# A change to a kernel

A Trainium2 kernel in raw Bass. Each change is traced through the code before it is run; then its result is given, and at the end why.

## The inputs

From the reference program:

~~~python
D_MODEL = 2048
BATCH = 1
SEQ = 256
DEPTH = 1
DEC_BATCH = 8
DEC_SEQ = 8
PAST_LEN = 2048
PAGE_SIZE = 128
ATT_HEADS = 8
HEAD_DIM = 128
D_ATT = ATT_HEADS * HEAD_DIM
D_CONV = D_MODEL - D_ATT
CONV_WIDTH = 3
DIL_PAIRS = ((128, 1), (512, 4), (2048, 16))
ATT_WINDOW = max(w for w, _ in DIL_PAIRS)
BAND_BLOCK = 128
ROPE_THETA = 10000.0
PEER_HEADS = 8
N_SUBKEYS = 128
N_EXPERTS = N_SUBKEYS * N_SUBKEYS
PEER_KEY_DIM = 256
PEER_TOPK = 16
PEER_TOKEN_BLOCK = 128
PLE_DIM = 256
DEEPNORM_ALPHA = (2.0 * DEPTH) ** 0.25
DEEPNORM_BETA = (8.0 * DEPTH) ** -0.25
LN_EPS = 1e-5
kernel_name = "hymba_dilated_conv_peer_decoder_step"
_drawn_inputs = setup_inputs
def setup_inputs(seed: int = 0) -> dict:
    key = jax.random.key(seed)
    ks = jax.random.split(key, 24)
    nrm = lambda k, shape, s: jax.random.normal(k, shape, jnp.float32) * s
    n_buf = min(ATT_WINDOW, PAST_LEN)
    d_in = 3 * D_ATT + 3 * D_CONV
    return {
        "x_prompt": nrm(ks[0], (BATCH, SEQ, D_MODEL), 1.0),
        "x_sample": nrm(ks[1], (DEC_BATCH, DEC_SEQ, D_MODEL), 1.0),
        "state_attn_k": nrm(ks[2], (DEPTH, DEC_BATCH, n_buf, ATT_HEADS, HEAD_DIM), 1.0),
        "state_attn_v": nrm(ks[3], (DEPTH, DEC_BATCH, n_buf, ATT_HEADS, HEAD_DIM), 1.0),
        "state_conv": nrm(ks[4], (DEPTH, DEC_BATCH, CONV_WIDTH - 1, D_CONV), 1.0),
        "p_prompt": nrm(ks[5], (DEPTH, BATCH, SEQ, PLE_DIM), 1.0),
        "p_sample": nrm(ks[6], (DEPTH, DEC_BATCH, DEC_SEQ, PLE_DIM), 1.0),
        "w_in": nrm(ks[7], (DEPTH, D_MODEL, d_in), D_MODEL ** -0.5),
        "w_conv": nrm(ks[8], (DEPTH, CONV_WIDTH, D_CONV), CONV_WIDTH ** -0.5),
        "w_out": nrm(ks[9], (DEPTH, D_MODEL, D_MODEL), D_MODEL ** -0.5 * DEEPNORM_BETA),
        "ln1_g": 1.0 + nrm(ks[10], (DEPTH, D_MODEL), 0.01),
        "ln1_b": nrm(ks[11], (DEPTH, D_MODEL), 0.01),
        "peer_wq": nrm(ks[12], (DEPTH, D_MODEL, PEER_HEADS * PEER_KEY_DIM), D_MODEL ** -0.5),
        "peer_subkeys": nrm(ks[13], (DEPTH, 2, N_SUBKEYS, PEER_KEY_DIM // 2), (PEER_KEY_DIM // 2) ** -0.5),
        "peer_u": nrm(ks[14], (DEPTH, N_EXPERTS, D_MODEL), D_MODEL ** -0.5),
        "peer_v": nrm(ks[15], (DEPTH, N_EXPERTS, D_MODEL), DEEPNORM_BETA),
        "ln2_g": 1.0 + nrm(ks[16], (DEPTH, D_MODEL), 0.01),
        "ln2_b": nrm(ks[17], (DEPTH, D_MODEL), 0.01),
        "ple_gate": nrm(ks[18], (DEPTH, D_MODEL, D_MODEL), D_MODEL ** -0.5),
        "ple_proj": nrm(ks[19], (DEPTH, PLE_DIM, D_MODEL), PLE_DIM ** -0.5),
    }
def setup_inputs(seed=0):
    import zlib
    import numpy as np
    out = dict(_drawn_inputs(seed))
    spreads = {}
    factors = {}
    for name, (base, spread) in spreads.items():
        noise = np.random.default_rng([zlib.crc32(name.encode()), seed]).standard_normal(out[name].shape)
        drawn = base * np.exp(spread * noise) if base else spread * noise
        out[name] = __import__('jax').numpy.asarray(drawn.astype(out[name].dtype))
    for name, factor in factors.items():
        out[name] = (out[name] * factor).astype(out[name].dtype)
    return out
~~~

## The kernel

This version passes the check below. Parts that the changes do not touch are left out, as marked.

~~~python
import concourse.bass as bass
from concourse import mybir
from contextlib import ExitStack
D = 2048
HEADS, DH = 8, 128
DA = HEADS * DH
DC = D - DA
TP, NB, NS = 256, 8, 8
TS = NB * NS
N = TS + TP
PAST = 2048
KT = D // 128
SCALE = float(DH) ** -0.5
ALPHA = 2.0 ** 0.25
EPS = 1e-5
TILES = [(0, TS), (TS, 128), (TS + 128, 128)]
PH, NK, TOPK = 8, 128, 16
NF = 2 * PH
PLE = 256
CW = 512
KP = 4
PPC = KT // KP
GA, RA = 96, 8
OLD = 16 * GA
GB, RB = 128, 4
SCOLS = GA * RA + TS + GB * RB
ZW = 2 + TP + NB * (2 + NS)
Z0 = 2 + TP
NSLOT = 8
PHASES = [("u", 1, 8), ("u", 2, 8), ("v", 1, 8), ("u", 0, 4), ("v", 2, 8), ("v", 0, 4)]
STARTS = [sum(p[2] for p in PHASES[:n]) for n in range(len(PHASES))]
BLOCKS = sum(p[2] for p in PHASES)
def decoder_step(nc, x_p, x_s, st_k, st_v, st_c, p_p, p_s, w_in, w_conv, w_out, ln1_g, ln1_b,
# ... lines 34 to 39 left out
    ALU = mybir.AluOpType
    ACT = mybir.ActivationFunctionType
    AX = mybir.AxisListType.X
    ds = bass.ds
    KB = 1024
# ... lines 45 to 49 left out
    vst = st_v.rearrange("a b n h d -> (a b) n (h d)")
    oks = o_ks.rearrange("a b n h d -> (a b) n (h d)")
    ovs = o_vs.rearrange("a b n h d -> (a b) n (h d)")
# ... lines 53 to 60 left out
    BASE = 16512
    used = []
    def at(name, shape, dt, off):
        used.append(name)
        return nc.alloc_sbuf_tensor_at(name, shape, dt, offset=BASE + off)
# ... lines 66 to 68 left out
    ka = at("keys_old", [GA, RA, DA], f32, 0)
    kb = at("keys_last", [GB, RB, DA], f32, 32 * KB)
# ... lines 71 to 78 left out
    va = at("values_old", [GA, RA, DA], f32, 48 * KB)
    vb = at("values_last", [GB, RB, DA], f32, 80 * KB)
# ... lines 81 to 86 left out
    qkv_s = at("qkv_decode", [TS, 3 * DA], f32, 96 * KB)
    qt = at("q_T", [128, HEADS, N], f32, 108 * KB)
# ... lines 89 to 93 left out
    ppt = at("prompt_probs_T", [128, 2, 3, 128], f32, 147 * KB)
    ktb = at("old_k_T", [128, 2, 512], f32, 128 * KB)
    ssm = at("decode_scores", [64, SCOLS], f32, 132 * KB)
    pta = at("probs_T_old", [GA, RA, 64], f32, 138 * KB)
    ptb = at("probs_T_last", [GB, RB, 64], f32, 140 * KB)
    ptc = at("probs_T_new", [TS, 64], f32, 141 * KB)
    qpad = at("q_padded", [128, HEADS, 64], f32, 142 * KB)
    thi = at("act_T_hi", [128, KT, N], f32r, 152 * KB)
    tlo = at("act_T_lo", [128, KT, N], f32r, 172 * KB)
    yacc = at("expert_sums", [128, 3, D], f32, 152 * KB)
    yhalf = at("expert_sums_half", [TS, D], f32, 176 * KB)
    S0 = 184 * KB
    top = at("top_values", [128, NF, TOPK], f32, S0)
    topi = at("top_keys", [128, NF, TOPK], u32, S0 + 1 * KB)
# ... lines 108 to 115 left out
    def small(name, shape, dt, size):
        n = size
        for s in shape[1:]:
            n *= s
        t = at(name, shape, dt, off[0])
        off[0] += (n + 31) // 32 * 32
        return t
    ident = small("identity", [128, 128], f32, 4)
# ... lines 124 to 127 left out
    mx = small("row_max", [128, 4], f32, 4)
# ... lines 129 to 143 left out
    ms_add = small("decode_mask_add", [64, SCOLS], bf16, 2)
    ms_mul = small("decode_mask_mul", [64, SCOLS], bf16, 2)
    mc_add = small("new_mask_add", [64, NB, TS], bf16, 2)
    mc_mul = small("new_mask_mul", [64, NB, TS], bf16, 2)
# ... lines 148 to 159 left out
    with ctx:
        PS = ctx.enter_context(nc.psum_tensor("psum", [128, 8, 512], f32))
        sem = lambda name: ctx.enter_context(nc.semaphore(name))
# ... lines 163 to 168 left out
        dstep = sem("dve_step")
# ... lines 170 to 174 left out
        s_score, s_neg, s_exp, s_prob = sem("p_scores"), sem("p_negmax"), sem("p_exp"), sem("p_probs")
        s_pT, s_pok, s_pv, s_po = sem("p_probs_T"), sem("p_probs_T_ok"), sem("p_out"), sem("p_out_copied")
        k_in, v_in, v_used = sem("keys_in"), sem("values_in"), sem("values_used")
        q_pad, kT_raw, kT_ok = sem("q_pad_ready"), sem("old_kT_psum"), sem("old_kT_copied")
        d_score, d_neg, d_exp, d_prob = sem("d_scores"), sem("d_negmax"), sem("d_exp"), sem("d_probs")
        d_pT, d_pok = sem("d_probs_T"), sem("d_probs_T_ok")
        att_ok = sem("decode_att_done")
        var_ok, std_ok = sem("ln_var_ready"), sem("ln_std_ready")
        ln_ok = sem("ln_done")
        ln1_in, ln2_in = sem("ln1_in"), sem("ln2_in")
        sc_psum, sc_ok = sem("scores_psum"), sem("scores_copied")
        g_sub, g_exp = sem("gate_logits"), sem("gate_exp")
        g_free, g_token = sem("ring_free"), sem("pool_token_done")
# ... lines 188 to 198 left out
        def rows_of(buf, t):
            return buf[0:TILES[t][1], t, :]
        block = ctx.enter_context(nc.Block())
        @block.sync
        def _(sp):
            copies = [0]
            def copy_part(src, dst, b, j):
                n = (PAST - NS) * DA // 128
                s = src[b, NS:PAST, :] if isinstance(b, int) else src[ds(b, 1), NS:PAST, :].rearrange("a n d -> (a n) d")
                o = dst[b, 0:PAST - NS, :] if isinstance(b, int) else dst[ds(b, 1), 0:PAST - NS, :].rearrange("a n d -> (a n) d")
                s = s.rearrange("n d -> (n d)").rearrange("(p m) -> p m", m=n)
                o = o.rearrange("n d -> (n d)").rearrange("(p m) -> p m", m=n)
                sp.dma_start(o[16 * j:16 * j + 16, :], s[16 * j:16 * j + 16, :]).then_inc(kvcopy, 16)
            def load_piece(view, cols, pc, k):
                slot = k % 2
                if not (isinstance(pc, int) and pc < 2):
                    sp.wait_ge(w_lo_ready, pc - 1)
                sp.dma_start(raw[:, slot, :, :], view[:, k * KP:(k + 1) * KP, cols]).then_inc(w_in_s[slot], 16)
            def load_chunks(view, col0, pc0, pairs, src=None, dst=None, b0=0, peel=False):
                if peel:
                    for h in range(2):
                        for k in range(PPC):
                            load_piece(view, slice(col0 + h * CW, col0 + (h + 1) * CW), pc0 + h * PPC + k, k)
                            copy_part(src, dst, b0, PPC * h + k)
                    col0, pc0, b0, pairs = col0 + 2 * CW, pc0 + 2 * PPC, b0 + 1, pairs - 1
                if pairs == 1:
                    for h in range(2):
                        for k in range(PPC):
                            load_piece(view, slice(col0 + h * CW, col0 + (h + 1) * CW), pc0 + h * PPC + k, k)
                            if src is not None:
                                copy_part(src, dst, b0, PPC * h + k)
                    return
                with sp.Fori(0, pairs) as i:
                    for h in range(2):
                        for k in range(PPC):
                            load_piece(view, ds(i * (2 * CW) + (col0 + h * CW), CW),
                                       i * (2 * PPC) + (pc0 + h * PPC + k), k)
                            if src is not None:
                                copy_part(src, dst, i + b0, PPC * h + k)
            sp.dma_start(ident[:, :], c_ident).then_inc(x_in, 16)
            sp.dma_start(xt[:, 1:3, :], xp_v).then_inc(x_in, 16)
            sp.dma_start(xt[0:TS, 0, :], xs_v).then_inc(x_in, 16)
            sp.dma_start(crow[:, :], st_c.rearrange("a b j d -> (a b j) d")).then_inc(c_in, 16)
            sp.dma_start(subn[:, :, :], subkeys.rearrange("a q k c -> k (a q) c")).then_inc(c_in, 16)
            for dst, src in ((cosb, c_cos), (sinb, c_sin), (mp_add, c_mp_add), (mp_mul, c_mp_mul),
                             (ms_add, c_ms_add), (ms_mul, c_ms_mul), (mc_add, c_mc_add),
                             (mc_mul, c_mc_mul), (iota, c_iota)):
                sp.dma_start(dst[...], src).then_inc(c2_in, 16)
            with nc.allow_non_contiguous_dma(reason="3072 weights, once"):
                sp.dma_start(cw[:, :, :], w_conv.rearrange("a j (f p) -> p (a j) f", p=128)).then_inc(c2_in, 16)
# ... lines 249 to 252 left out
            sp.wait_ge(rope_ok, 1)
            sp.dma_start(okp, qkv_p[:, :, DA:2 * DA]).then_inc(out_s, 16)
            sp.dma_start(ovp, qkv_p[:, :, 2 * DA:3 * DA]).then_inc(out_s, 16)
            for b in range(NB):
                sp.dma_start(oks[b, PAST - NS:PAST, :], qkv_s[b * NS:(b + 1) * NS, DA:2 * DA]).then_inc(out_s, 16)
                sp.dma_start(ovs[b, PAST - NS:PAST, :], qkv_s[b * NS:(b + 1) * NS, 2 * DA:3 * DA]).then_inc(out_s, 16)
            sp.wait_ge(zl_out, 1)
            sp.dma_start(o_cp.rearrange("a b j d -> (a b j) d"), zrows[0:2, :]).then_inc(zrow_s, 16)
            sp.dma_start(o_cs.rearrange("a b j d -> (a b j) d"), zrows[2:2 + 2 * NB, :]).then_inc(zrow_s, 16)
            sp.wait_ge(zrow_s, 32)
            def load_k(b):
                bb = ds(b, 1)
                sp.dma_start(ka[:, :, :], kst[bb, 0:OLD, :].rearrange("a (g r) d -> (a g) r d", r=16)[:, 0:RA, :]).then_inc(k_in, 16)
                sp.dma_start(kb[:, :, :], kst[bb, OLD:PAST, :].rearrange("a (g r) d -> (a g) r d", r=RB)).then_inc(k_in, 16)
            def load_v(b):
                bb = ds(b, 1)
                sp.dma_start(va[:, :, :], vst[bb, 0:OLD, :].rearrange("a (g r) d -> (a g) r d", r=16)[:, 0:RA, :]).then_inc(v_in, 16)
                sp.dma_start(vb[:, :, :], vst[bb, OLD:PAST, :].rearrange("a (g r) d -> (a g) r d", r=RB)).then_inc(v_in, 16)
            load_k(0)
            sp.wait_ge(out_s, 16 * (2 + 2 * NB))
            for j in range(8):
                copy_part(vst, ovs, 2, j)
            sp.wait_ge(s_po, HEADS)
            load_v(0)
            with sp.Fori(1, NB) as b:
                sp.wait_ge(kT_raw, b * 24)
                load_k(b)
                sp.wait_ge(v_used, b)
                load_v(b)
            sp.wait_ge(att_ok, 1)
            sp.dma_start(xt[:, 1:3, :], xp_v).then_inc(x_in, 16)
            sp.dma_start(xt[0:TS, 0, :], xs_v).then_inc(x_in, 16)
            sp.dma_start(ln1[:, 0, :], ln1_g.rearrange("a d -> (a d)").partition_broadcast(128)).then_inc(ln1_in, 16)
            sp.dma_start(ln1[:, 1, :], ln1_b.rearrange("a d -> (a d)").partition_broadcast(128)).then_inc(ln1_in, 16)
            load_chunks(wout_v, 0, 48, 2, kst, oks, 6)
            load_chunks(wq_v, 0, 64, 2, vst, ovs, 0)
            for b in range(3, 8):
                for j in range(8):
                    copy_part(vst, ovs, b, j)
            sp.dma_start(xt[TS:128, 0, :], xt[0:TS, 0, :]).then_inc(pack_in, 16)
            sp.wait_ge(sc_ok, 12)
            sp.dma_start(ln2[:, 0, :], ln2_g.rearrange("a d -> (a d)").partition_broadcast(128)).then_inc(ln2_in, 16)
            sp.dma_start(ln2[:, 1, :], ln2_b.rearrange("a d -> (a d)").partition_broadcast(128)).then_inc(ln2_in, 16)
            sp.wait_ge(pack_rd, 1)
            for n, s in enumerate([k for k, p in zip(STARTS, PHASES) if p[1] == 0]):
                for half in range(2):
                    sp.dma_start(idx_all[half * TS:(half + 1) * TS, s * TOPK:(s + 4) * TOPK],
# ... lines 300 to 315 left out
        def _(pool):
            nc.gpsimd.memset(tok[:, :], 0.0).then_inc(g_token, 1)
            def low(pc, slot):
                pool.wait_ge(w_hi_ready, pc + 1)
                nc.gpsimd.tensor_tensor(wlo[:, slot, :, :], raw[:, slot, :, :],
                                        whi[:, slot, :, :].bitcast(f32), ALU.subtract).then_inc(w_lo_ready, 1)
            def lows(first, count):
                with pool.Fori(0, count // 2) as i:
                    for slot in range(2):
                        low(i * 2 + (first + slot), slot)
# ... lines 326 to 328 left out
            def gathers(k, half, table):
                for j in range(TOPK):
                    if j % 4 == 0:
                        pool.wait_ge(g_token, k * 4 + (j // 4 + 1))
                        pool.wait_ge(idx_st, k + 1)
                        pool.wait_ge(g_free, k * TOPK + (j + 4))
                        nc.gpsimd.tensor_tensor(tok[:, :], tok[:, :], tok[:, :], ALU.add).then_inc(g_token, 1)
                    pool.indirect_dma_start(ring[:, j % NSLOT, :], None, table,
                                            bass.IndirectOffsetOnAxis(idxc[:, half, j:j + 1], 0)).then_inc(g_in[j % NSLOT], 16)
# ... lines 338 to 344 left out
        def _(act):
            A = nc.scalar.activation
            def hi(pc, slot):
                act.wait_ge(w_in_s[slot], (pc - slot) * 8 + 16)
                if not (isinstance(pc, int) and pc < 2):
                    act.wait_ge(w_used, pc - 1)
                A(whi[:, slot, :, :], raw[:, slot, :, :], ACT.Copy).then_inc(w_hi_ready, 1)
            def his(first, count):
                with act.Fori(0, count // 2) as i:
                    for slot in range(2):
                        hi(i * 2 + (first + slot), slot)
            def transposed_hi(use):
                for n in range(12):
                    t, g = divmod(n, 4)
                    c0, r = TILES[t]
                    act.wait_ge(tp_done, use * 12 + n + 1)
                    A(thi[:, 4 * g:4 * g + 4, c0:c0 + r],
                      PS[:, n % 8, :].rearrange("p (a c) -> p a c", a=4)[:, :, 0:r], ACT.Copy).then_inc(th_ready, 1)
            transposed_hi(0)
            act.wait_ge(small_T, 1)
            A(zbuf[:, :, Z0:ZW].rearrange("p f (b j) -> p f b j", b=NB)[:, :, :, 0:2],
              PS[:, 4, 0:128].rearrange("p (f b j) -> p f b j", f=8, b=NB), ACT.Copy).then_inc(small_ok, 1)
            act.wait_ge(small_T, 2)
            A(subT[:, :, :], PS[:, 5, 0:256].rearrange("p (a c) -> p a c", a=2), ACT.Copy).then_inc(small_ok, 1)
            hi(0, 0)
            hi(1, 1)
            his(2, 46)
            act.wait_ge(zl_T, 1)
            act.wait_ge(w_lo_ready, 48)
            A(zrows[:, :], PS[0:2 + 2 * NB, 0:2, :].rearrange("p a c -> p (a c)"), ACT.Copy).then_inc(zl_out, 1)
            act.wait_ge(conv_m, 1)
            A(thi[:, 8:16, TS:N], ubuf[:, :, 0:TP], ACT.Copy).then_inc(conv_hi, 1)
            for b in range(NB):
                A(thi[:, 8:16, b * NS:(b + 1) * NS], ubuf[:, :, Z0 + 10 * b:Z0 + 10 * b + NS], ACT.Copy).then_inc(conv_hi, 1)
            for j in range(16):
                act.wait_ge(qk_T, j + 1)
                dst = (qt, kt_)[j % 2]
                A(dst[:, j // 2, :], PS[:, 2 + j % 6, 0:N], ACT.Copy).then_inc(qk_ok, 1)
            for h in range(HEADS):
                e = h % 2
                act.wait_ge(s_neg, h + 1)
                A(psm[:, e, 0, :], psm[:, e, 0, :], ACT.Exp, bias=nmx[:, e, 0:1], scale=SCALE)
                A(psm[:, e, 1:3, :], psm[:, e, 1:3, :], ACT.Exp, bias=nmx[:, e, 1:2], scale=SCALE).then_inc(s_exp, 1)
                act.wait_ge(s_pT, h + 1)
                A(ppt[:, e, :, :].rearrange("p a c -> p (a c)"), PS[:, 2 + e, 0:384], ACT.Copy).then_inc(s_pok, 1)
            with act.Fori(0, NB) as b:
                for n in range(24):
                    act.wait_ge(kT_raw, b * 24 + (n + 1))
                    w = 4 * (GA if n < 16 else GB)
                    A(ktb[:, n % 2, 0:w], PS[:, 3 + n % 3, 0:w], ACT.Copy).then_inc(kT_ok, 1)
                act.wait_ge(d_neg, b + 1)
                A(ssm[:, :], ssm[:, :], ACT.Exp, bias=nmx[0:64, 0, 0:1], scale=SCALE).then_inc(d_exp, 1)
                act.wait_ge(d_pT, b + 1)
                A(pta[:, :, :].rearrange("p a c -> p (a c)"), PS[0:GA, 6, :], ACT.Copy)
                A(ptb[:, :, :].rearrange("p a c -> p (a c)"), PS[:, 7, 0:256], ACT.Copy)
                A(ptc[:, :], PS[0:TS, 7, 256:320], ACT.Copy).then_inc(d_pok, 1)
            def layer_norm_root(n):
                act.wait_ge(var_ok, n + 1)
                A(std[:, 0:1], vst_[:, :], ACT.Sqrt).then_inc(std_ok, 1)
            act.wait_ge(att_ok, 1)
            his(48, 16)
            for n in range(3):
                layer_norm_root(n)
            transposed_hi(1)
            his(64, 16)
            for n in range(12):
                act.wait_ge(sc_psum, n + 1)
                t, g = divmod(n, 4)
                r = TILES[(1, 2, 0)[t]][1]
                A(sc[0:r, (1, 2, 0)[t], 4 * g:4 * g + 4, :].rearrange("p a c -> p (a c)"),
                  PS[0:r, n % 8, :], ACT.Copy).then_inc(sc_ok, 1)
            for n, t in enumerate((1, 2, 0)):
                r = TILES[t][1]
                act.wait_ge(g_sub, n + 1)
                A(gates[0:r, t, :], gates[0:r, t, :], ACT.Exp).then_inc(g_exp, 1)
            for n, (t, w) in enumerate(((1, 128), (2, 128), (0, 64))):
                act.wait_ge(dots, n + 1)
                A(hdot[:, t, 0:w], hdot[:, t, 0:w], ACT.Gelu).then_inc(gelu_ok, 1)
            for n in range(3, 6):
                layer_norm_root(n)
            transposed_hi(2)
            for t in range(3):
                c0, r = TILES[t]
                act.wait_ge(pT_psum, t + 1)
                A(pT[:, :, c0:c0 + r], PS[:, 4 + t, 0:256].rearrange("p (a c) -> p a c", a=2)[:, :, 0:r], ACT.Copy).then_inc(pT_ok, 1)
            def sigmoids(c, bank):
                act.wait_ge(w_used, c * PPC + 84)
                if not (isinstance(c, int) and c == 0):
                    act.wait_ge(fin_ok, c)
                for t in range(3):
                    r = TILES[t][1]
                    m = A(gsig[0:r, t, :], PS[0:r, bank + t, :], ACT.Sigmoid)
                m.then_inc(sig_ok, 1)
            act.wait_ge(fold_rd, 1)
            for c in range(4):
                for k in range(PPC):
# ... lines 441 to 445 left out
        def _(dve):
            V = nc.vector
            step = [0]
            def link(ins, base=None, inc=True):
                step[0] += 1
                ins.then_inc(dstep, 1)
                dve.wait_ge(dstep, step[0] if base is None else base + step[0])
            def transposed_lo(use):
                for n in range(12):
                    t, g = divmod(n, 4)
                    c0, r = TILES[t]
                    dve.wait_ge(th_ready, use * 12 + n + 1)
                    V.tensor_tensor(tlo[:, 4 * g:4 * g + 4, c0:c0 + r],
                                    PS[:, n % 8, :].rearrange("p (a c) -> p a c", a=4)[:, :, 0:r],
                                    thi[:, 4 * g:4 * g + 4, c0:c0 + r].bitcast(f32), ALU.subtract).then_inc(tl_ready, 1)
            def prompt_out(h):
                e = h % 2
                dve.wait_ge(s_pv, h + 1)
                link(V.tensor_scalar(thi[:, h, TS:N], PS[:, 4 + e, 0:TP], 1.0, None, ALU.mult))
                V.tensor_tensor(tlo[:, h, TS:N], PS[:, 4 + e, 0:TP], thi[:, h, TS:N].bitcast(f32), ALU.subtract).then_inc(s_po, 1)
            V.memset(zbuf[:, :, 0:2], 0.0).then_inc(z_pad, 1)
            transposed_lo(0)
# ... lines 468 to 511 left out
            V.tensor_copy(zl[:, :, 2:2 + 2 * NB].rearrange("p f (b j) -> p f b j", b=NB),
                          zbuf[:, :, Z0:ZW].rearrange("p f (b j) -> p f b j", b=NB)[:, :, :, NS:NS + 2]).then_inc(zl_ready, 1)
            W2 = ZW - 2
            for j in range(3):
# ... lines 516 to 541 left out
            for h in range(HEADS):
# ... lines 543 to 547 left out
                link(V.reduce_max(mx[:, 1:2], w[:, 128:384], AX))
                V.tensor_scalar(nmx[:, e, :], mx[:, 0:2], -SCALE, None, ALU.mult).then_inc(s_neg, 1)
                dve.wait_ge(s_exp, h + 1)
                for q, (a, b) in enumerate(((0, 128), (128, 384))):
# ... lines 552 to 555 left out
                V.tensor_scalar(w[:, 0:128], w[:, 0:128], rs[:, 2:3], None, ALU.mult)
                link(V.tensor_scalar(w[:, 128:384], w[:, 128:384], rs[:, 3:4], None, ALU.mult))
                V.memset(mx[:, 3:4], 0.0).then_inc(s_prob, 1)
                if h > 0:
                    prompt_out(h - 1)
            prompt_out(HEADS - 1)
            V.memset(qpad[:, :, :], 0.0).then_inc(dstep, 1)
            step[0] += 1
            dve.wait_ge(dstep, step[0])
            base0, PER = step[0], 12
            with dve.Fori(0, NB) as b:
                step[0] = base0
                ib = b * PER
                for h in range(1):
                    pass
                q_diag = qpad[:, :, :].rearrange("p h c -> p (h c)")
                for h in range(HEADS):
                    m = V.tensor_scalar(qpad[:, h, h * NS:(h + 1) * NS], qt[:, h, ds(b * NS, NS)], 1.0, None, ALU.mult)
                V.tensor_scalar(ms_add[:, GA * RA:GA * RA + TS], mc_add[:, ds(b, 1), :].rearrange("p a c -> p (a c)"), 1.0, None, ALU.mult)
                m = V.tensor_scalar(ms_mul[:, GA * RA:GA * RA + TS], mc_mul[:, ds(b, 1), :].rearrange("p a c -> p (a c)"), 1.0, None, ALU.mult)
                link(m, ib)
                V.memset(mx[:, 2:3], 0.0).then_inc(q_pad, 1)
                dve.wait_ge(d_score, b + 1)
                V.tensor_tensor(ssm[:, 0:480], PS[0:64, 0, 0:480], ms_add[:, 0:480], ALU.add)
                V.tensor_tensor(ssm[:, 480:832], PS[0:64, 1, 0:352], ms_add[:, 480:832], ALU.add)
                link(V.tensor_tensor(ssm[:, 832:SCOLS], PS[0:64, 2, :], ms_add[:, 832:SCOLS], ALU.add), ib)
                link(V.reduce_max(mx[0:64, 0:1], ssm[:, :], AX), ib)
                V.tensor_scalar(nmx[0:64, 0, 0:1], mx[0:64, 0:1], -SCALE, None, ALU.mult).then_inc(d_neg, 1)
                dve.wait_ge(d_exp, b + 1)
                link(V.scalar_tensor_tensor(out=ssm[:, :], in0=ssm[:, :], scalar=1.0, in1=ms_mul[:, :],
                                            op0=ALU.mult, op1=ALU.mult, accum_out=rs[0:64, 0:1]), ib)
                link(V.reciprocal(rs[0:64, 1:2], rs[0:64, 0:1]), ib)
                link(V.tensor_scalar(ssm[:, :], ssm[:, :], rs[0:64, 1:2], None, ALU.mult), ib)
                V.memset(mx[:, 3:4], 0.0).then_inc(d_prob, 1)
                dve.wait_ge(v_used, b + 1)
                o = PS[:, 7, 384:448].rearrange("p (h s) -> p h s", h=HEADS)
                hi_ = thi[:, 0:8, ds(b * NS, NS)]
                link(V.tensor_scalar(hi_, o, 1.0, None, ALU.mult), ib)
                link(V.tensor_tensor(tlo[:, 0:8, ds(b * NS, NS)], o, hi_.bitcast(f32), ALU.subtract), ib)
                for _ in range(4):
                    link(V.memset(mx[:, 2:3], 0.0), ib)
            step[0] = base0 + NB * PER
            V.memset(mx[:, 0:4], 0.0).then_inc(att_ok, 1)
            dve.wait_ge(x_in, 16 * 5)
            with dve.Fori(0, 2) as i:
                for h in range(2):
                    dve.wait_ge(w_used, i * 8 + (48 + 4 * (h + 1)))
                    for t in range(3):
                        o = xt[0:TILES[t][1], t, ds(i * (2 * CW) + h * CW, CW)]
                        m = V.scalar_tensor_tensor(out=o, in0=o, scalar=ALPHA, in1=PS[0:TILES[t][1], 4 * h + t, :],
                                                   op0=ALU.mult, op1=ALU.add)
# ... lines 607 to 631 left out
            def top16(n, t):
# ... lines 633 to 672 left out
                V.tensor_tensor(g, ctop[0:r, :, :], ctop[0:r, :, 0:1].broadcast_to([r, PH, TOPK]),
                                ALU.subtract).then_inc(g_sub, 1)
                V.tensor_single_scalar(cint[0:r, 0, :, :], cidx[0:r, :, :], 4, ALU.logical_shift_right)
                link(V.tensor_single_scalar(cint[0:r, 1, :, :], cidx[0:r, :, :], 15, ALU.bitwise_and))
# ... lines 677 to 694 left out
            def stage(k, half, base=None):
                return V.tensor_scalar(idxc[:, half, :], idx_all[:, ds(k * TOPK, TOPK) if base is None else ds(base, TOPK)], 0, None, ALU.add)
# ... lines 697 to 703 left out
            stage(0, 0).then_inc(idx_st, 1)
            V.memset(mx[:, 0:1], 0.0).then_inc(g_free, NSLOT)
            for n, ((kind, t, nb), k0) in enumerate(zip(PHASES, STARTS)):
                x = xt[:, t, :]
                y = yacc[:, t, :]
                if n == 2:
                    top16(2, 0)
                    V.memset(mx[:, 1:2], 0.0).then_inc(pack_rd, 1)
                if n == 3:
                    dve.wait_ge(pack_in, 16 * 6)
                if kind == "v":
                    m = [1, 2, 0].index(t)
                    dve.wait_ge(gelu_ok, m + 1)
                    w = 128 if t else 64
                    link(V.tensor_tensor(hdot[:, t, 0:w], hdot[:, t, 0:w], gates[:, t, 0:w], ALU.mult))
                if n == 2:
                    dve.wait_ge(pack_in, 16 * 6)
                base1, PER1 = step[0], 3
                with dve.Fori(0, nb // 2) as i:
                    step[0] = base1
                    ib = i * PER1
                    if kind == "v":
                        link(V.tensor_scalar(ablk[:, :], hdot[:, t, ds(i * 32, 32)], 1.0, None, ALU.mult), ib)
                    for half in range(2):
                        k = i * 2 + (k0 + half)
                        V.tensor_scalar(idxc[:, 1 - half, :], idx_all[:, ds(i * 32 + (k0 + half + 1) * TOPK, TOPK)], 0, None, ALU.add).then_inc(idx_st, 1)
                        for j in range(TOPK):
                            g = ring[:, j % NSLOT, :]
# ... lines 732 to 737 left out
                                dve.wait_ge(g_free, k * TOPK + (NSLOT + j))
                                V.scalar_tensor_tensor(out=y, in0=g, scalar=ablk[:, c:c + 1], in1=y,
                                                       op0=ALU.mult, op1=ALU.add).then_inc(g_free, 1)
                        dve.wait_ge(g_free, k * TOPK + (NSLOT + TOPK))
                    if kind == "u":
                        link(V.tensor_scalar(hdot[:, t, ds(i * 32, 32)], hblk[:, :], 1.0, None, ALU.mult), ib)
                    while step[0] < base1 + PER1:
                        link(V.memset(mx[:, 2:3], 0.0), ib)
                step[0] = base1 + PER1 * (nb // 2)
                if kind == "u":
                    V.memset(mx[:, 3:4], 0.0).then_inc(dots, 1)
            V.memset(mx[:, 0:1], 0.0).then_inc(fold_rd, 1)
            dve.wait_ge(ln2_in, 32)
            for n, t in enumerate((1, 2, 0)):
                r = TILES[t][1]
                if t == 0:
# ... lines 754 to 778 left out
        def _(pe):
            MM, TR = nc.tensor.matmul, nc.tensor.transpose
            def transposes(use):
                for n in range(12):
                    t, g = divmod(n, 4)
                    r = TILES[t][1]
                    if n >= 8:
                        pe.wait_ge(tl_ready, use * 12 + n - 7)
                    for j in range(4):
                        m = TR(PS[:, n % 8, 128 * j:128 * j + r], xt[0:r, t, (4 * g + j) * 128:(4 * g + j + 1) * 128],
                               ident[0:r, 0:r])
                    m.then_inc(tp_done, 1)
            def split_mm(out, lhs, rhs, start, stop):
                (lh, ll), (rh, rl) = lhs, rhs
                MM(out, lh, rh, start=start, stop=False)
                MM(out, lh, rl, start=False, stop=False)
                return MM(out, ll, rh, start=False, stop=stop)
            def token_piece(pc, k, bank):
                pe.wait_ge(w_lo_ready, pc + 1)
                s = k % 2
                for kk in range(KP):
                    q = k * KP + kk
                    for t in range(3):
                        c0 = TILES[t][0]
                        m = split_mm(PS[:, bank + t, :], (thi[:, q, c0:c0 + 128], tlo[:, q, c0:c0 + 128]),
                                     (whi[:, s, kk, :], wlo[:, s, kk, :]), q == 0, q == KT - 1)
                m.then_inc(w_used, 1)
            def feature_piece(pc, k, bank):
                pe.wait_ge(w_lo_ready, pc + 1)
                s = k % 2
                for kk in range(KP):
                    q = k * KP + kk
                    for j in range(4):
                        cc = slice(j * 128, (j + 1) * 128)
                        m = split_mm(PS[:, bank + j, 0:N], (whi[:, s, kk, cc], wlo[:, s, kk, cc]),
                                     (thi[:, q, :], tlo[:, q, :]), q == 0, q == KT - 1)
                m.then_inc(w_used, 1)
            def chunks(piece, cc0, pairs, free0):
                with pe.Fori(0, pairs) as i:
                    for h in range(2):
                        for k in range(PPC):
                            if k == 0 and free0:
                                pe.wait_ge(acc_free, i * 2 + (cc0 + h - 1))
                            piece(i * 8 + (cc0 * 4 + h * 4 + k), k, 4 * h)
# ... lines 823 to 856 left out
            def prompt_scores(h):
                e = h % 2
                for t in range(2):
                    m = MM(PS[:, e, 128 * t:128 * t + 128 * (t + 1)], qt[:, h, TS + 128 * t:TS + 128 * (t + 1)],
                           kt_[:, h, TS:TS + 128 * (t + 1)], start=True, stop=True)
                m.then_inc(s_score, 1)
            prompt_scores(0)
            prompt_scores(1)
            for h in range(HEADS):
# ... lines 866 to 873 left out
                if h >= 2:
                    pe.wait_ge(s_po, h - 1)
                vals = lambda t: qkv_p[:, t, 2 * DA + h * DH:2 * DA + (h + 1) * DH]
                MM(PS[:, 4 + e, 0:128], vals(0), ppt[:, e, 0, :], start=True, stop=True)
                MM(PS[:, 4 + e, 128:256], vals(0), ppt[:, e, 1, :], start=True, stop=False)
                MM(PS[:, 4 + e, 128:256], vals(1), ppt[:, e, 2, :], start=False, stop=True).then_inc(s_pv, 1)
            pe.wait_ge(s_po, HEADS)
            with pe.Fori(0, NB) as b:
                pe.wait_ge(k_in, b * 32 + 32)
                src = lambda n, j: (ka[:, n // 2, ((n % 2) * 4 + j) * DH:((n % 2) * 4 + j + 1) * DH] if n < 16
                                    else kb[:, (n - 16) // 2, ((n % 2) * 4 + j) * DH:((n % 2) * 4 + j + 1) * DH])
                def key_transposes(n):
                    w = GA if n < 16 else GB
                    for j in range(4):
                        m = TR(PS[:, 3 + n % 3, j * w:(j + 1) * w], src(n, j), ident[0:w, 0:w])
                    m.then_inc(kT_raw, 1)
                    return m
                def key_scores(n):
                    w = GA if n < 16 else GB
                    if n < 16:
                        r = n // 2
                        o = PS[0:64, 0, r * GA:(r + 1) * GA] if r < 5 else PS[0:64, 1, (r - 5) * GA:(r - 4) * GA]
                    else:
                        r = (n - 16) // 2
                        o = PS[0:64, 2, r * GB:(r + 1) * GB]
                    for j in range(4):
                        h = (n % 2) * 4 + j
                        m = MM(o, qpad[:, h, :], ktb[:, n % 2, j * w:(j + 1) * w], start=(h == 0), stop=(h == 7))
                    return m
                key_transposes(0)
                key_transposes(1)
                pe.wait_ge(q_pad, b + 1)
                for n in range(24):
                    pe.wait_ge(kT_ok, b * 24 + (n + 1))
                    key_scores(n)
                    if n + 2 < 24:
                        key_transposes(n + 2)
                    elif n == 22:
                        pass
                for h in range(HEADS):
                    m = MM(PS[0:64, 1, 288:352], qpad[:, h, :], kt_[:, h, 0:TS], start=(h == 0), stop=(h == 7))
                m.then_inc(d_score, 1)
                pe.wait_ge(d_prob, b + 1)
                MM(PS[0:GA, 6, 0:64], ssm[:, 0:GA], ident[0:64, 0:64], start=True, stop=True)
                for r in range(1, RA):
                    TR(PS[0:GA, 6, r * 64:(r + 1) * 64], ssm[:, r * GA:(r + 1) * GA], ident[0:64, 0:64])
                for r in range(RB):
                    TR(PS[:, 7, r * 64:(r + 1) * 64], ssm[:, 832 + r * GB:832 + (r + 1) * GB], ident[0:64, 0:64])
                TR(PS[0:TS, 7, 256:320], ssm[:, 768:832], ident[0:64, 0:64]).then_inc(d_pT, 1)
                pe.wait_ge(d_pok, b + 1)
                pe.wait_ge(v_in, b * 32 + 32)
                for h in range(HEADS):
                    hc = slice(h * DH, (h + 1) * DH)
                    o = PS[:, 7, 384 + h * NS:384 + (h + 1) * NS]
                    qc = slice(h * NS, (h + 1) * NS)
                    for r in range(RA):
                        MM(o, va[:, r, hc], pta[:, r, qc], start=(r == 0), stop=False)
                    for r in range(RB):
                        MM(o, vb[:, r, hc], ptb[:, r, qc], start=False, stop=False)
                    m = MM(o, qkv_s[:, 2 * DA + h * DH:2 * DA + (h + 1) * DH], ptc[:, qc], start=False, stop=True)
                m.then_inc(v_used, 1)
            pe.wait_ge(att_ok, 1)
            for h in range(2):
                for k in range(PPC):
                    token_piece(48 + h * 4 + k, k, 4 * h)
            for h in range(2):
                pe.wait_ge(acc_free, 13 + h)
                for k in range(PPC):
# ... lines 942 to 983 left out
def _rope_tables():
# ... lines 985 to 995 left out
    return cos, sin
def _branches(dist, ok=True):
    n = 0
    for w, d in ((128, 1), (512, 4), (2048, 16)):
        n = n + ((dist >= 0) & (dist <= w) & (dist % d == 0) & ok).astype(int)
    return n
# ... lines 1002 to 1018 left out
_INS = ["x_prompt", "x_sample", "state_attn_k", "state_attn_v", "state_conv", "p_prompt", "p_sample",
        "w_in", "w_conv", "w_out", "ln1_g", "ln1_b", "peer_wq", "peer_subkeys", "peer_u", "peer_v",
        "ln2_g", "ln2_b", "ple_gate", "ple_proj"]
_OUTS = [(1, TP, D), (NB, NS, D), (1, 1, TP, HEADS, DH), (1, 1, TP, HEADS, DH), (1, 1, 2, DC),
         (1, NB, PAST, HEADS, DH), (1, NB, PAST, HEADS, DH), (1, NB, 2, DC)]
def kernel(**inputs):
# ... lines 1025 to 1030 left out
    def give(name, a):
        a = _np.ascontiguousarray(a)
        arrays[name] = a
        args.append(nc.dram_tensor(name, a.shape, _mybir.dt.from_np(a.dtype), kind="ExternalInput").ap())
# ... lines 1035 to 1037 left out
    consts = [_np.eye(128, dtype=_np.float32), cos, sin, *_masks(),
              _np.tile(_np.arange(TOPK, dtype=_np.float32), (128, 1))]
    for i, a in enumerate(consts):
        give(f"const_{i}", a)
    for i, shape in enumerate(_OUTS):
        args.append(nc.dram_tensor(f"out_{i}", shape, _mybir.dt.float32, kind="ExternalOutput").ap())
# ... lines 1044 to 1047 left out
~~~

## The check

Each version is built for the chip and then run in the instruction-level simulator with its race detector on. The run must end, and the outputs must be finite and agree with the reference within bounds. A version can fail by a data race, a semaphore race, a deadlock, NaN or inf, wrong values, a read of memory that it has not written, or a refusal by the build. The simulator fills memory that was never written with NaN and refuses most reads of bytes that still belong to an earlier tile.

## Change 1, to the kernel above

~~~diff
--- before.py
+++ after.py
@@ -98,6 +98,7 @@
     ptb = at("probs_T_last", [GB, RB, 64], f32, 140 * KB)
     ptc = at("probs_T_new", [TS, 64], f32, 141 * KB)
     qpad = at("q_padded", [128, HEADS, 64], f32, 142 * KB)
+    osb = at("decode_out", [128, 2 * DH], f32, 144 * KB)
     thi = at("act_T_hi", [128, KT, N], f32r, 152 * KB)
     tlo = at("act_T_lo", [128, KT, N], f32r, 172 * KB)
     yacc = at("expert_sums", [128, 3, D], f32, 152 * KB)
@@ -178,6 +179,7 @@
         q_pad, kT_raw, kT_ok = sem("q_pad_ready"), sem("old_kT_psum"), sem("old_kT_copied")
         d_score, d_neg, d_exp, d_prob = sem("d_scores"), sem("d_negmax"), sem("d_exp"), sem("d_probs")
         d_pT, d_pok = sem("d_probs_T"), sem("d_probs_T_ok")
+        d_out, d_oT, d_oread = sem("d_out_copied"), sem("d_out_T"), sem("d_out_T_read")
         att_ok = sem("decode_att_done")
         var_ok, std_ok = sem("ln_var_ready"), sem("ln_std_ready")
         ln_ok = sem("ln_done")
@@ -270,15 +272,21 @@
                 sp.dma_start(vb[:, :, :], vst[bb, OLD:PAST, :].rearrange("a (g r) d -> (a g) r d", r=RB)).then_inc(v_in, 16)
             load_k(0)
             sp.wait_ge(out_s, 16 * (2 + 2 * NB))
-            for j in range(8):
-                copy_part(vst, ovs, 2, j)
             sp.wait_ge(s_po, HEADS)
             load_v(0)
-            with sp.Fori(1, NB) as b:
-                sp.wait_ge(kT_raw, b * 24)
-                load_k(b)
+            sp.wait_ge(kT_raw, 24)
+            load_k(1)
+            with sp.Fori(1, NB - 1) as b:
+                sp.wait_ge(kT_raw, b * 24 + 24)
+                load_k(b + 1)
+                for j in range(4):
+                    copy_part(vst, ovs, b + 1, j)
                 sp.wait_ge(v_used, b)
                 load_v(b)
+                for j in range(4, 8):
+                    copy_part(vst, ovs, b + 1, j)
+            sp.wait_ge(v_used, NB - 1)
+            load_v(NB - 1)
             sp.wait_ge(att_ok, 1)
             sp.dma_start(xt[:, 1:3, :], xp_v).then_inc(x_in, 16)
             sp.dma_start(xt[0:TS, 0, :], xs_v).then_inc(x_in, 16)
@@ -286,9 +294,6 @@
             sp.dma_start(ln1[:, 1, :], ln1_b.rearrange("a d -> (a d)").partition_broadcast(128)).then_inc(ln1_in, 16)
             load_chunks(wout_v, 0, 48, 2, kst, oks, 6)
             load_chunks(wq_v, 0, 64, 2, vst, ovs, 0)
-            for b in range(3, 8):
-                for j in range(8):
-                    copy_part(vst, ovs, b, j)
             sp.dma_start(xt[TS:128, 0, :], xt[0:TS, 0, :]).then_inc(pack_in, 16)
             sp.wait_ge(sc_ok, 12)
             sp.dma_start(ln2[:, 0, :], ln2_g.rearrange("a d -> (a d)").partition_broadcast(128)).then_inc(ln2_in, 16)
@@ -387,17 +392,33 @@
                 A(psm[:, e, 1:3, :], psm[:, e, 1:3, :], ACT.Exp, bias=nmx[:, e, 1:2], scale=SCALE).then_inc(s_exp, 1)
                 act.wait_ge(s_pT, h + 1)
                 A(ppt[:, e, :, :].rearrange("p a c -> p (a c)"), PS[:, 2 + e, 0:384], ACT.Copy).then_inc(s_pok, 1)
-            with act.Fori(0, NB) as b:
+            def key_copies(b):
                 for n in range(24):
                     act.wait_ge(kT_raw, b * 24 + (n + 1))
                     w = 4 * (GA if n < 16 else GB)
-                    A(ktb[:, n % 2, 0:w], PS[:, 3 + n % 3, 0:w], ACT.Copy).then_inc(kT_ok, 1)
+                    A(ktb[:, n % 2, 0:w], PS[:, 3 + n % 2, 0:w], ACT.Copy).then_inc(kT_ok, 1)
+            def exps(b):
                 act.wait_ge(d_neg, b + 1)
                 A(ssm[:, :], ssm[:, :], ACT.Exp, bias=nmx[0:64, 0, 0:1], scale=SCALE).then_inc(d_exp, 1)
+            def prob_copies(b):
                 act.wait_ge(d_pT, b + 1)
                 A(pta[:, :, :].rearrange("p a c -> p (a c)"), PS[0:GA, 6, :], ACT.Copy)
                 A(ptb[:, :, :].rearrange("p a c -> p (a c)"), PS[:, 7, 0:256], ACT.Copy)
                 A(ptc[:, :], PS[0:TS, 7, 256:320], ACT.Copy).then_inc(d_pok, 1)
+            def out_copies(b):
+                act.wait_ge(v_used, b + 1)
+                for i in range(4):
+                    m = A(osb[32 * i:32 * i + 16, :], PS[32 * i:32 * i + 16, 5, 0:256], ACT.Copy)
+                m.then_inc(d_out, 1)
+            key_copies(0)
+            exps(0)
+            with act.Fori(1, NB) as b:
+                key_copies(b)
+                prob_copies(b - 1)
+                exps(b)
+                out_copies(b - 1)
+            prob_copies(NB - 1)
+            out_copies(NB - 1)
             def layer_norm_root(n):
                 act.wait_ge(var_ok, n + 1)
                 A(std[:, 0:1], vst_[:, :], ACT.Sqrt).then_inc(std_ok, 1)
@@ -559,23 +580,22 @@
                 if h > 0:
                     prompt_out(h - 1)
             prompt_out(HEADS - 1)
-            V.memset(qpad[:, :, :], 0.0).then_inc(dstep, 1)
-            step[0] += 1
-            dve.wait_ge(dstep, step[0])
-            base0, PER = step[0], 12
-            with dve.Fori(0, NB) as b:
-                step[0] = base0
-                ib = b * PER
-                for h in range(1):
-                    pass
-                q_diag = qpad[:, :, :].rearrange("p h c -> p (h c)")
+            V.memset(osb[:, :], 0.0)
+            link(V.memset(qpad[:, :, :], 0.0))
+            def pad_queries(b, ib):
+                col = slice(b * NS, (b + 1) * NS) if isinstance(b, int) else ds(b * NS, NS)
+                bb = slice(b, b + 1) if isinstance(b, int) else ds(b, 1)
                 for h in range(HEADS):
-                    m = V.tensor_scalar(qpad[:, h, h * NS:(h + 1) * NS], qt[:, h, ds(b * NS, NS)], 1.0, None, ALU.mult)
-                V.tensor_scalar(ms_add[:, GA * RA:GA * RA + TS], mc_add[:, ds(b, 1), :].rearrange("p a c -> p (a c)"), 1.0, None, ALU.mult)
-                m = V.tensor_scalar(ms_mul[:, GA * RA:GA * RA + TS], mc_mul[:, ds(b, 1), :].rearrange("p a c -> p (a c)"), 1.0, None, ALU.mult)
+                    V.tensor_scalar(qpad[:, h, h * NS:(h + 1) * NS], qt[:, h, col], 1.0, None, ALU.mult)
+                for m_, c_ in ((ms_add, mc_add), (ms_mul, mc_mul)):
+                    m = V.tensor_scalar(m_[:, GA * RA:GA * RA + TS], c_[:, bb, :].rearrange("p a c -> p (a c)"),
+                                        1.0, None, ALU.mult)
                 link(m, ib)
                 V.memset(mx[:, 2:3], 0.0).then_inc(q_pad, 1)
+            def softmax(b, ib):
                 dve.wait_ge(d_score, b + 1)
+                if not isinstance(b, int):
+                    dve.wait_ge(d_pT, b)
                 V.tensor_tensor(ssm[:, 0:480], PS[0:64, 0, 0:480], ms_add[:, 0:480], ALU.add)
                 V.tensor_tensor(ssm[:, 480:832], PS[0:64, 1, 0:352], ms_add[:, 480:832], ALU.add)
                 link(V.tensor_tensor(ssm[:, 832:SCOLS], PS[0:64, 2, :], ms_add[:, 832:SCOLS], ALU.add), ib)
@@ -587,14 +607,27 @@
                 link(V.reciprocal(rs[0:64, 1:2], rs[0:64, 0:1]), ib)
                 link(V.tensor_scalar(ssm[:, :], ssm[:, :], rs[0:64, 1:2], None, ALU.mult), ib)
                 V.memset(mx[:, 3:4], 0.0).then_inc(d_prob, 1)
-                dve.wait_ge(v_used, b + 1)
-                o = PS[:, 7, 384:448].rearrange("p (h s) -> p h s", h=HEADS)
-                hi_ = thi[:, 0:8, ds(b * NS, NS)]
+            def decode_out(b, ib):
+                dve.wait_ge(d_oT, b + 1)
+                col = slice(b * NS, (b + 1) * NS) if isinstance(b, int) else ds(b * NS, NS)
+                o = PS[:, 7, 384:448].rearrange("p (g i s) -> p i g s", g=2, s=NS)
+                hi_ = thi[:, 0:8, col].rearrange("p (i g) s -> p i g s", i=4)
+                lo_ = tlo[:, 0:8, col].rearrange("p (i g) s -> p i g s", i=4)
                 link(V.tensor_scalar(hi_, o, 1.0, None, ALU.mult), ib)
-                link(V.tensor_tensor(tlo[:, 0:8, ds(b * NS, NS)], o, hi_.bitcast(f32), ALU.subtract), ib)
-                for _ in range(4):
-                    link(V.memset(mx[:, 2:3], 0.0), ib)
-            step[0] = base0 + NB * PER
+                V.tensor_tensor(lo_, o, hi_.bitcast(f32), ALU.subtract).then_inc(d_oread, 1)
+                dve.wait_ge(d_oread, b + 1)
+            pad_queries(0, None)
+            softmax(0, None)
+            base0, PER = step[0], 7
+            with dve.Fori(1, NB) as b:
+                step[0] = base0
+                ib = (b - 1) * PER
+                pad_queries(b, ib)
+                softmax(b, ib)
+                decode_out(b - 1, ib)
+                assert step[0] == base0 + PER
+            step[0] = base0 + (NB - 1) * PER
+            decode_out(NB - 1, None)
             V.memset(mx[:, 0:4], 0.0).then_inc(att_ok, 1)
             dve.wait_ge(x_in, 16 * 5)
             with dve.Fori(0, 2) as i:
@@ -718,7 +751,7 @@
                     link(V.tensor_tensor(hdot[:, t, 0:w], hdot[:, t, 0:w], gates[:, t, 0:w], ALU.mult))
                 if n == 2:
                     dve.wait_ge(pack_in, 16 * 6)
-                base1, PER1 = step[0], 3
+                base1, PER1 = step[0], 1
                 with dve.Fori(0, nb // 2) as i:
                     step[0] = base1
                     ib = i * PER1
@@ -741,8 +774,7 @@
                         dve.wait_ge(g_free, k * TOPK + (NSLOT + TOPK))
                     if kind == "u":
                         link(V.tensor_scalar(hdot[:, t, ds(i * 32, 32)], hblk[:, :], 1.0, None, ALU.mult), ib)
-                    while step[0] < base1 + PER1:
-                        link(V.memset(mx[:, 2:3], 0.0), ib)
+                    assert step[0] == base1 + PER1
                 step[0] = base1 + PER1 * (nb // 2)
                 if kind == "u":
                     V.memset(mx[:, 3:4], 0.0).then_inc(dots, 1)
@@ -878,28 +910,26 @@
                 MM(PS[:, 4 + e, 128:256], vals(0), ppt[:, e, 1, :], start=True, stop=False)
                 MM(PS[:, 4 + e, 128:256], vals(1), ppt[:, e, 2, :], start=False, stop=True).then_inc(s_pv, 1)
             pe.wait_ge(s_po, HEADS)
-            with pe.Fori(0, NB) as b:
+            def key_transposes(n):
+                w = GA if n < 16 else GB
+                for j in range(4):
+                    hc = slice(((n % 2) * 4 + j) * DH, ((n % 2) * 4 + j + 1) * DH)
+                    src = ka[:, n // 2, hc] if n < 16 else kb[:, (n - 16) // 2, hc]
+                    m = TR(PS[:, 3 + n % 2, j * w:(j + 1) * w], src, ident[0:w, 0:w])
+                m.then_inc(kT_raw, 1)
+            def key_scores(n):
+                w = GA if n < 16 else GB
+                if n < 16:
+                    r = n // 2
+                    o = PS[0:64, 0, r * GA:(r + 1) * GA] if r < 5 else PS[0:64, 1, (r - 5) * GA:(r - 4) * GA]
+                else:
+                    r = (n - 16) // 2
+                    o = PS[0:64, 2, r * GB:(r + 1) * GB]
+                for j in range(4):
+                    h = (n % 2) * 4 + j
+                    MM(o, qpad[:, h, :], ktb[:, n % 2, j * w:(j + 1) * w], start=(h == 0), stop=(h == 7))
+            def batch_scores(b):
                 pe.wait_ge(k_in, b * 32 + 32)
-                src = lambda n, j: (ka[:, n // 2, ((n % 2) * 4 + j) * DH:((n % 2) * 4 + j + 1) * DH] if n < 16
-                                    else kb[:, (n - 16) // 2, ((n % 2) * 4 + j) * DH:((n % 2) * 4 + j + 1) * DH])
-                def key_transposes(n):
-                    w = GA if n < 16 else GB
-                    for j in range(4):
-                        m = TR(PS[:, 3 + n % 3, j * w:(j + 1) * w], src(n, j), ident[0:w, 0:w])
-                    m.then_inc(kT_raw, 1)
-                    return m
-                def key_scores(n):
-                    w = GA if n < 16 else GB
-                    if n < 16:
-                        r = n // 2
-                        o = PS[0:64, 0, r * GA:(r + 1) * GA] if r < 5 else PS[0:64, 1, (r - 5) * GA:(r - 4) * GA]
-                    else:
-                        r = (n - 16) // 2
-                        o = PS[0:64, 2, r * GB:(r + 1) * GB]
-                    for j in range(4):
-                        h = (n % 2) * 4 + j
-                        m = MM(o, qpad[:, h, :], ktb[:, n % 2, j * w:(j + 1) * w], start=(h == 0), stop=(h == 7))
-                    return m
                 key_transposes(0)
                 key_transposes(1)
                 pe.wait_ge(q_pad, b + 1)
@@ -908,11 +938,10 @@
                     key_scores(n)
                     if n + 2 < 24:
                         key_transposes(n + 2)
-                    elif n == 22:
-                        pass
                 for h in range(HEADS):
                     m = MM(PS[0:64, 1, 288:352], qpad[:, h, :], kt_[:, h, 0:TS], start=(h == 0), stop=(h == 7))
                 m.then_inc(d_score, 1)
+            def batch_outputs(b):
                 pe.wait_ge(d_prob, b + 1)
                 MM(PS[0:GA, 6, 0:64], ssm[:, 0:GA], ident[0:64, 0:64], start=True, stop=True)
                 for r in range(1, RA):
@@ -922,16 +951,26 @@
                 TR(PS[0:TS, 7, 256:320], ssm[:, 768:832], ident[0:64, 0:64]).then_inc(d_pT, 1)
                 pe.wait_ge(d_pok, b + 1)
                 pe.wait_ge(v_in, b * 32 + 32)
-                for h in range(HEADS):
-                    hc = slice(h * DH, (h + 1) * DH)
-                    o = PS[:, 7, 384 + h * NS:384 + (h + 1) * NS]
-                    qc = slice(h * NS, (h + 1) * NS)
-                    for r in range(RA):
-                        MM(o, va[:, r, hc], pta[:, r, qc], start=(r == 0), stop=False)
-                    for r in range(RB):
-                        MM(o, vb[:, r, hc], ptb[:, r, qc], start=False, stop=False)
-                    m = MM(o, qkv_s[:, 2 * DA + h * DH:2 * DA + (h + 1) * DH], ptc[:, qc], start=False, stop=True)
+                tiles = ([(pta[:, r, :], va[:, r, :]) for r in range(RA)] +
+                         [(ptb[:, r, :], vb[:, r, :]) for r in range(RB)] +
+                         [(ptc[:, :], qkv_s[:, 2 * DA:3 * DA])])
+                for n, (p, v) in enumerate(tiles):
+                    for i in range(4):
+                        m = MM(PS[32 * i:32 * i + 16, 5, 0:256], p[:, 16 * i:16 * i + 16],
+                               v[:, 256 * i:256 * (i + 1)], start=(n == 0), stop=(n == len(tiles) - 1))
                 m.then_inc(v_used, 1)
+                pe.wait_ge(d_out, b + 1)
+                picks = ident[:, :].rearrange("p (i x) -> p i x", i=4)
+                for g in range(2):
+                    m = MM(PS[:, 7, 384 + 32 * g:416 + 32 * g], osb[:, g * DH:(g + 1) * DH],
+                           picks[:, :, g * NS:(g + 1) * NS], start=True, stop=True)
+                m.then_inc(d_oT, 1)
+            batch_scores(0)
+            with pe.Fori(1, NB) as b:
+                batch_scores(b)
+                batch_outputs(b - 1)
+            pe.wait_ge(d_oread, NB - 1)
+            batch_outputs(NB - 1)
             pe.wait_ge(att_ok, 1)
             for h in range(2):
                 for k in range(PPC):
~~~

### Trace

1. Hunks in order.
 - `osb` [128, 256] f32 is placed at 144 KB.
 - Semaphores `d_out`, `d_oT`, `d_oread` are added.
 - SP: the cache loads are re-timed, and the `vst` copies for batches 2 to 7 move into the load loop.
 - ACT: `key_copies`, `exps`, `prob_copies`, `out_copies` are pipelined by one batch, and key banks become `3 + n % 2`.
 - DVE: `osb` is zeroed, `pad_queries`, `softmax`, `decode_out` are split, and PER goes from 12 to 7.
 - DVE expert loop: PER1 goes from 3 to 1, with an assert.
 - PE: key transposes use banks 3 and 4, output matmuls accumulate in bank 5, and an identity product goes to bank 7.

2. Does `osb` overlap live bytes? `qpad` is 8*64*4 = 2 KB, so 142 to 144 KB. `osb` takes 1 KB, 144 to 145 KB, and `ppt` starts at 147 KB. The allocations in lines 89 to 93 are left out. If a prompt buffer such as `psm` lies there, the memset follows `prompt_out(7)`, which waited `s_pv` 8. PE raised that after its probability transposes and after `s_pok`, so prompt accesses have ended. No printed decode buffer overlaps.

3. SP key loads. `load_k(1)` waits `kT_raw` 24, the end of batch 0's transposes. At b=1 the wait is 48, then `load_k(2)`; at b=6 it is 168, then `load_k(7)`. Each value needs `k_in` to have reached 32(b+1) on PE, so two batches never mix on that semaphore. Value loads: `load_v(0)`, then `load_v(b)` after `v_used` b for 1 to 6, then `load_v(7)` after 7. `v_used` b lies after PE's `v_in` wait, so the same holds there.

4. Copy coverage. Old code: batch 2, then 3 to 7, with 0 and 1 beside `wq_v`. New code: `b + 1` for b = 1..6 gives 2..7, parts 0 to 3 and 4 to 7. The total is still 48 increments of `kvcopy`. Rows 0..2039 are disjoint from the rows of the new values.

5. Do two key banks suffice? `key_transposes(n + 2)` writes the bank of n after `kT_ok` b*24+n+1, so copy n is complete. Copy n+2 overwrites `ktb[:, n % 2]` only after `kT_raw` n+3, which PE raises after `key_scores(n)`; the Trainium skill's TensorE page says matmuls start and complete in program order. At a batch change, copies 22 and 23 were both waited for. Bank 5 is now free of key traffic.

6. Can the four queues lock? For b=1: PE scores 1 need `q_pad` 2, raised by `pad_queries(1)` before `softmax(1)`. ACT serves `key_copies(1)` first. PE outputs 0 need `d_prob` 1, done in the prologue, then raise `d_pT` 1. ACT does `prob_copies(0)` and raises `d_pok` 1. PE's output matmuls raise `v_used` 1 and PE waits `d_out` 1. ACT must pass `exps(1)`, needing `d_neg` 2; DVE `softmax(1)` needs `d_score` 2 and `d_pT` 1, both already raised. Then `out_copies(0)`, `d_oT` 1, `decode_out(0)`. The middle trip b=4 is identical with values 4 and 5. At the end PE waits `d_oread` 7, supplied by `decode_out(6)` in trip 7, then runs outputs 7 while ACT and DVE run their tails. No cycle.

7. Is `ssm` overwritten early? `softmax(b)` waits `d_pT` b, the completion of all `ssm` transposes of b-1. `ptc`'s transpose is the last and carries the increment. `softmax(0)` has no predecessor. Banks 0 to 2 are rewritten only after `q_pad` b+1, which follows linked `softmax(b - 1)`. `qpad` and the mask columns are rewritten after `d_score` b and the completed mask multiplication.

8. Bank 7: `decode_out(b - 1)` reads 384:448 late, after `softmax(b)` has already raised `d_prob` b+1. Can outputs b write bank 7 meanwhile? PE must first pass `q_pad` b+2 in scores b+1, which DVE raises after `wait_ge(d_oread, b)` inside `decode_out(b - 1)`. The last batch has no scores after it, and `pe.wait_ge(d_oread, NB - 1)` covers exactly that gap. ACT's bank 7 reads for b also follow PE's transposes, so they cannot meet DVE's read.

9. Bank 5: four groups interleave, at partitions 0, 32, 64, 96, 16 rows each. Each uses `start` at n=0. The PSUM page of the Trainium skill clears bits per bank and written quadrant and calls groups in different quadrants independent, so one start does not spoil another. All contractions start at row 0, so only column tiles differ. The 256 columns fit half a bank. ACT reads after `v_used`, and PE's next write follows `d_out`. `pta` is rewritten by `prob_copies(b)` after ACT's own `v_used` b wait.

10. Head arithmetic. Probability columns 16i..16i+15 are heads 2i, 2i+1; value columns 256i.. are the same two heads. Row 32i+8g+s with columns g*128.. is head 2i+g. `picks` selects row 32i+8g+s, giving bank column 384+32g+8i+s. `decode_out` reads (g i s) as i, g, s and writes head 2i+g. For head 5: i=2, g=1, column 432, agreeing. The off-diagonal halves are never picked.

11. Unwritten rows: ACT writes rows 32i..32i+15 of `osb`, yet the product contracts 128. The memset fills the others with zero. ACT's first write descends from `q_pad` 1, after the memset chain whose following `qpad` memset was waited for on DVE's FIFO queue. The next osb write follows `v_used`, behind PE's previous osb reads. Operands: outputs start at legal quadrants, and APs have at most three free dims. `picks` has free shape 4x8 against 32 output columns, equal in count; whether the builder wants equal shapes is not printed, a small risk.

12. `dstep`: `pad_queries` links once, `softmax` five times, `decode_out` once, so 7 = PER. Trip 1 uses base 0, trip 7 base 42, and the tail restarts at base0+49. The final tlo write is covered by `d_oread` 8 before `att_ok`.

13. Expert loop: the printed path has one link for "u" and one for "v", so PER1=1 agrees. Lines 732 to 737 are left out; a link hidden there would trip the assert. In the "v" branch the printed ordering is carried by `g_free`, which waits out readers of `ablk`; for "u", the `hdot` copy is linked before `hblk` is reused.

14. Every traced hazard is closed. The riskiest access is DVE's late read of bank 7, closed by `d_oread` through `q_pad` and, for the last batch, by PE's explicit wait. Remaining doubt is the 4x8 operand shape and the unseen lines. The forecast is a pass.

Verdict before the run: it passes the check (chance of passing: 86 in 100).

### Result

The version passed the check.

## Why change 1 passed

A near version failed with a data race:

~~~text
PsumBankConflict: PSUM bank conflict (core 0): DVE READ(psum) and the earlier PE WRITE(psum) both use PSUM bank 7, partitions 0-31, and nothing orders them: the earlier instruction is PE instruction #4276 and engine DVE is only synchronized with PE instructions through #4263.
Prior Instruction I-6861 :  PE Matmult out=[dt.float32@psum_set+3840:[[4096, 64], [1, 64]]] in=[dt.float32@identity_97_set:[[128, 64], [1, 64]], dt.float32@decode_scores_79_set+768:[[1344, 64], [1, 64]]] start_tensor_calc=True stop_tensor_calc=True is_transpose=True tile_size=(64, 64) tile_position=(0, 0)  update:S[d_probs_T]++1
[cut]
~~~

From that version to this one:

~~~diff
--- before.py
+++ after.py
@@ -180,5 +180,5 @@
         d_score, d_neg, d_exp, d_prob = sem("d_scores"), sem("d_negmax"), sem("d_exp"), sem("d_probs")
         d_pT, d_pok = sem("d_probs_T"), sem("d_probs_T_ok")
-        d_out, d_oT = sem("d_out_copied"), sem("d_out_T")
+        d_out, d_oT, d_oread = sem("d_out_copied"), sem("d_out_T"), sem("d_out_T_read")
         att_ok = sem("decode_att_done")
         var_ok, std_ok = sem("ln_var_ready"), sem("ln_std_ready")
@@ -615,8 +615,9 @@
                 lo_ = tlo[:, 0:8, col].rearrange("p (i g) s -> p i g s", i=4)
                 link(V.tensor_scalar(hi_, o, 1.0, None, ALU.mult), ib)
-                link(V.tensor_tensor(lo_, o, hi_.bitcast(f32), ALU.subtract), ib)
+                V.tensor_tensor(lo_, o, hi_.bitcast(f32), ALU.subtract).then_inc(d_oread, 1)
+                dve.wait_ge(d_oread, b + 1)
             pad_queries(0, None)
             softmax(0, None)
-            base0, PER = step[0], 8
+            base0, PER = step[0], 7
             with dve.Fori(1, NB) as b:
                 step[0] = base0
@@ -969,4 +970,5 @@
                 batch_scores(b)
                 batch_outputs(b - 1)
+            pe.wait_ge(d_oread, NB - 1)
             batch_outputs(NB - 1)
             pe.wait_ge(att_ok, 1)
~~~

The place most easily broken is bank 7 at the loop's end. In the last trip `decode_out(6)` reads columns 384:448 after `softmax(7)` has raised `d_prob` to 8. PE can then start `batch_outputs(7)`, whose transposes write bank 7 at other columns. Inside the loop, `batch_scores` stands between two output calls, and its `q_pad` wait follows the previous `decode_out` on DVE. No scores follow the last trip, so `pe.wait_ge(d_oread, NB - 1)` holds PE until seven `decode_out` calls, `decode_out(0)` to `decode_out(6)`, have finished their reads.

The near version has neither `d_oread` nor that wait. Its message names a DVE read against the PE transpose of `decode_scores` at offset 3840, that is 7*512 + 256, which raises `d_probs_T`. DVE is synchronized through #4263 and the transpose is #4276. The 13 instructions of `batch_outputs` up to the `d_pT` increment (1 + 7 + 4 + 1) fill that gap exactly if #4263 is the last `picks` product, so no scores lie between. The DVE instruction is not printed; it is likely one of the two reads in `decode_out(6)`.

The rule comes from the message, and the Trainium skill's PSUM page agrees: two engines must not touch one bank and quadrant at once, even at disjoint columns. A collision on the chip is not run.

The trace in hindsight. The forecast was right. Step 8 decided it: it found the missing scores after the last batch and named the exact wait. Step 6 showed that the wait cannot lock, because `decode_out(6)` supplies the value 7. Recounted and correct: 48 copy increments, waits 48 and 168, seven links, bases 0, 42 and 49, column 432. Step 2 rested partly on left-out allocations and step 13 on left-out lines of the expert loop. The result settles the operand-shape doubt of step 11, since the build accepted `picks`, and the assert doubt of step 13.

To carry over. When a loop is software-pipelined and one stage is peeled after it, check each PSUM bank's late reader against the peeled writer: the wait that protected it inside the loop may belong to a stage that the tail no longer runs. Compare whole banks and quadrants, not columns.
